# A change to a kernel

A Trainium2 kernel in raw Bass. Each change is traced through the code before it is run; then its result is given, and at the end why.

## The inputs

From the reference program:

~~~python
D_MODEL = 1024
BATCH = 1
SEQ = 256
DEPTH = 2
GRID_W = 64
CTX_LEN = 256
D_MIX = 1024
HEAD_DIM = 64
EPS = 1e-6
A_GROUPS = 4
A_WIDTH = A_GROUPS * HEAD_DIM
CHUNK = 128
B_HEADS = 8
B_KV_HEADS = 2
B_GROUP = B_HEADS // B_KV_HEADS
B_WIDTH = B_HEADS * HEAD_DIM
B_KV_WIDTH = B_KV_HEADS * HEAD_DIM
Q_BLOCK = 128
ATTN_SCALE = HEAD_DIM ** -0.5
ROPE_THETA = 10000.0
HALF_ROT = HEAD_DIM // 2
ROPE_FREQS = HALF_ROT // 2
C_HEADS = 4
C_WIDTH = C_HEADS * HEAD_DIM
M_CHUNK = 128
F_BIAS_LO = 3.0
F_BIAS_HI = 6.0
SPLIT_SIZES = (A_WIDTH, A_WIDTH, A_WIDTH,
               B_WIDTH, B_KV_WIDTH, B_KV_WIDTH, B_WIDTH,
               C_WIDTH, C_WIDTH, C_WIDTH, C_WIDTH, C_WIDTH, 4 * C_HEADS)
D_IN = 3 * A_WIDTH + 2 * B_WIDTH + 2 * B_KV_WIDTH + 5 * C_WIDTH + 4 * C_HEADS
N_MIXERS = 2
N_A_LAYERS = (DEPTH + 1) // 2
N_B_LAYERS = DEPTH // 2
ATTN_SCALE_2 = HEAD_DIM ** -0.5
A_DILATED = ((128, 1), (512, 4), (2048, 16))
A_N_GROUPS = 3
B_HEADS_2 = D_MODEL // HEAD_DIM
def setup_inputs(seed=0):
    out = dict(first_inputs(seed))
    for name, value in second_inputs(seed + 1).items():
        if name != "x":
            out[name + "_2"] = value
    return out
def setup_inputs(seed=0):
    import zlib
    import numpy as np
    out = dict(_drawn_inputs(seed))
    spreads = {}
    factors = {'b_ada': 4.506,
     'g_norm': 5.502,
     'b_s': 8.0,
     'g_q': 8.0,
     'g_k': 8.0,
     'g_head': 8.0,
     'norm_mix_2': 8.0,
     'norm_ffn_2': 4.813,
     'rel_bias_2': 4.696,
     'a_q_norm_2': 8.0,
     'a_k_norm_2': 8.0,
     'b_f_bias_2': 8.0,
     'b_q_norm_2': 8.0,
     'b_k_norm_2': 8.0,
     'router_group_b_2': 7.751,
     'router_expert_b_2': 8.0}
    for name, (base, spread) in spreads.items():
        noise = np.random.default_rng([zlib.crc32(name.encode()), seed]).standard_normal(out[name].shape)
        drawn = base * np.exp(spread * noise) if base else spread * noise
        out[name] = __import__('jax').numpy.asarray(drawn.astype(out[name].dtype))
    for name, factor in factors.items():
        out[name] = (out[name] * factor).astype(out[name].dtype)
    return out
~~~

## The kernel

This version passes the check below. Parts that the changes do not touch are left out, as marked.

~~~python
from contextlib import ExitStack
import numpy as np
import concourse.bass as bass
from concourse import mybir
F32 = mybir.dt.float32
F32R = mybir.dt.float32r
ALU = mybir.AluOpType
ACT = mybir.ActivationFunctionType
AX = mybir.AxisListType
D = 1024
KB = D // 128
T = 4
# ... lines 13 to 19 left out
D_IN = 3344
# ... lines 21 to 32 left out
CHUNKS = [(3072, 3344), (1024, 1536), (512, 1024), (0, 512), (2048, 2560), (2560, 3072), (1536, 2048)]
CTX_LAST = [(3328, 3344), (1280, 1536), None, None, (2304, 2560), (2560, 2816), None]
VC, VCC, VC2, VG, VNM, VNF, VBS = 0, 8, 16, 24, 40, 56, 72
NVA = 80
K_ID, K_J, K_U, K_L, K_MU, K_ML, K_ONE, K_COS, K_SIN, K_W4, K_EPS, K_D1, K_D2, K_D3, K_H, K_SIDES, K_SUM = \
    0, 128, 256, 384, 512, 640, 768, 896, 1024, 1152, 1156, 1157, 1165, 1168, 1192, 1208, 1210
# ... lines 39 to 46 stand in the diff
OUTPUTS_BLOCK1 = 6
SIDE_CHUNK = (6, 5)
def max_steps(group):
    t0, blocks, _ = group
    return [(t, a) for t in range(2) for a in range(2)] if blocks == 4 else [(None, a) for a in range(2)]
def ring_items():
    items = []
# ... lines 54 to 62 stand in the diff
        for kind, layer, c in MODS_BEHIND[0].get(n, ()):
            chunk(kind, layer, c * 512, c * 512 + 512)
        if n + 1 < len(CHUNKS):
            items.append(("win", 0, *CHUNKS[n + 1], 1))
    for c in MODS_DURING[0]:
        chunk("ada2", 0, c * 512, c * 512 + 512)
    for n in range(2):
        chunk("wout", 0, n * 512, n * 512 + 512)
    for n, (lo, hi) in enumerate(CHUNKS):
# ... lines 72 to 78 left out
    for half in range(2):
# ... lines 80 to 86 left out
    for half in range(2):
# ... lines 88 to 93 left out
    for half in range(2):
# ... lines 95 to 98 left out
def build(nc, A, out):
    es = ExitStack()
    with es:
# ... lines 102 to 106 left out
        X = sb("X", T * D).rearrange("p (t d) -> p t d", t=T)
        xt_at = nc.sbuf_base
        assert xt_at == ring_at + 4 * (RING * SLOT + T * D)
        XT = sb("XT", KB * 512).rearrange("p (k n) -> p k n", k=KB)
        p_at = nc.sbuf_base
        Pf = sb("P", T * D_IN)
        P = Pf.rearrange("p (t d) -> p t d", t=T)
        q_at = nc.sbuf_base
        Qf = sb("Q", 5120)
# ... lines 116 to 133 left out
        VA, VB, VD = sb("VA", NVA), sb("VB", 48), sb("VD", 96)
        vrows = Qf[:, 4000:4384]
        silu_c = sb("silu_c", 40)
        M1 = sb("M1", 96).rearrange("p (l s j) -> p l s j", l=2, s=2)
        M2 = sb("M2", 96).rearrange("p (l j) -> p l j", l=2)
        A1 = sb("A1", 32).rearrange("p (l s j) -> p l s j", l=2, s=2)
# ... lines 140 to 148 left out
        RELB = sb("RELB", 48, rows=33)
# ... lines 150 to 163 left out
        WL = split("WL", RING * SLOT, ring_at).rearrange("p (c n) -> p c n", c=RING)
        XH = split("XH", KB * 512, q_at).rearrange("p (k n) -> p k n", k=KB)
# ... lines 166 to 171 stand in the diff
        def bank(b, lo=0, hi=512):
            return ps[:, b * 512 + lo:b * 512 + hi]
# ... lines 174 to 183 left out
        ss, rstd = sm(4), sm(4)
# ... lines 185 to 200 left out
        def S(name):
            if name not in sem:
                sem[name] = es.enter_context(nc.semaphore(name))
            return sem[name]
        full = [S(f"slot_full_{i}") for i in range(RING)]
        hk_hi = [S(f"hk_hi_{i}") for i in range(6)]
        hk_lo = [S(f"hk_lo_{i}") for i in range(4)]
# ... lines 208 to 214 stand in the diff
                     "out_done", "chain_pool", "gf_in", "rel_in", "moe_dve", "vec_in", "ada_used", "ada_rows_sb", "ada_sums_done", "ada_cols0", "x_in_0", "x_in_1", "x_in_2", "x_in_3",
                     "bz_tanh", "bz_silu", "zm_exp", "b_hi", "b_lo", "b_used", "y_hi", "y_lo", "gains", "xt_hi", "xt_lo", "win_lo", "win_used",
# ... lines 217 to 222 left out
            def up(self, name, k=1):
                self.n[name] = self.n.get(name, 0) + k
                return self.n[name]
# ... lines 226 to 228 left out
        for it in items:
            flat += [it + item for item in MOE_ITEMS] if it[0] == "moe" else [it]
        index = {}
        for n, it in enumerate(flat):
# ... lines 233 to 238 left out
        for n, it in enumerate(flat):
# ... lines 240 to 256 left out
        for n, it in enumerate(flat):
# ... lines 258 to 290 left out
            elif kind in ("awout", "bwout"):
                if first:
                    released.append(("out_first", 1 + (kind == "bwout")))
                else:
                    outs += 3 if it[2] == 0 else 1
                    released.append(("outp", outs))
                continue
            else:
                released.append(("w_lo", 48 * it[1] + MOE_ITEMS.index(it[2:4]) + 1))
                continue
            released.append(("proj", units))
# ... lines 302 to 316 stand in the diff
            x, part = MOE_ITEMS[m]
# ... lines 318 to 320 left out
        GI = Pf[:, 13092:13096].bitcast(mybir.dt.int32)
# ... lines 322 to 327 left out
        def _(sp):
# ... lines 329 to 387 left out
            for t in LAT:
                sp.wait_ge(S("x_tile"), X_MOE[1] - 3 + t)
                sp.dma_start(out[0, (t - 2) * 128:(t - 1) * 128, :], X[:, t, :]).then_inc(S("out_done"), 16)
# ... lines 391 to 470 left out
        def pool_block2(pool):
            def table(part, v, dst, sem_):
                pair, g = v // 3, v % 3
                base = hankel[part, g, 16 * g + 2 * pair:16 * g + 2 * pair + 2, :]
# ... lines 475 to 480 stand in the diff
                table(0, v, HBH[:, v], hk_hi[v])
            for v in range(4):
                table(1, v, HBL[:, v], hk_lo[v])
            def out_low(kind, q):
                it, w, hi, lo = out_block(kind, q)
                pool.wait_ge(S("wo_hi"), 16 + q + 1)
                nc.gpsimd.tensor_tensor(lo, w, hi.bitcast(F32), ALU.subtract).then_inc(S("wo_lo"), 1)
# ... lines 488 to 499 left out
        def act_block2(act, c, link, norm, transposed_rows, evict, from_dve, rstd_small, exponentials, row_sums, row_logs, gate_rows_out, s_):
            def split_x(n, half):
                act.wait_ge(S("xt_act"), 4 * n + 2 * half - 2)
                act.wait_ge(S("xt_dve"), 4 * n + 2 * half - 2)
# ... lines 504 to 521 left out
            def qkv(item_kind, chunks, first, gain, beside=None):
                def high(n, k):
                    high_of(item_kind, chunks, first, n, k)
                def transposed(dst, col):
                    for t in range(2):
                        act.wait_ge(S("p2a"), c.up("p2a"))
                        s_.activation(dst[:, :, 128 * t:128 * t + 128],
                                      bank(4 + t).rearrange("p (a n) -> p a n", a=4), ACT.Identity,
                                      scale=G2[:, col:col + 1]).then_inc(S("a2p"), 1)
                def out(kind, dst, t):
                    if kind == "v":
                        evict(dst[:, t, :], lambda b: b)
                    else:
                        u = c.up("evict") - 1
                        act.wait_ge(S("proj"), u + 1)
                        s_.activation(PTf[:, 512 * t:512 * t + 512], bank(u % 4), ACT.Copy)
                        s_.activation(Ef[:, 512 * t:512 * t + 512], bank(u % 4), ACT.Square).then_inc(S("evict"), 1)
                act.wait_ge(S("pv"), c.at("units"))
                before = None
                for n, (kind, _, dst) in enumerate(chunks):
# ... lines 542 to 554 left out
                    before = (dst, gain + (kind == "k")) if kind != "v" else None
# ... lines 556 to 602 left out
            def root_of_squares(t):
                link(s_.activation(XS[:, t, :], X[:, t, :], ACT.Square, accum_out=ss[:, t:t + 1]))
                s_.activation(rstd[:, t:t + 1], ss[:, t:t + 1], ACT.Sqrt, scale=1.0 / D, bias=eps).then_inc(S("a2d"), 1)
# ... lines 606 to 609 left out
            def moe(i):
# ... lines 611 to 614 left out
                for k in range(0, KB, 2):
                    act.wait_ge(S("xs_T"), c.up("xs_T", 2) - 1)
                    s_.activation(XT[:, k, 256:512], bank(k, 256, 512), ACT.Identity, scale=A2[:, i, 1, k:k + 1]
                                  ).then_inc(S("xt_act"), 1)
# ... lines 619 to 628 left out
                def high(m):
                    item_ready(act, first + m)
                    if m == 2:
                        act.wait_ge(S("px"), 8 * i + 8)
                    if m >= CONV:
                        name, value = conv_used(i, m - CONV)
                        act.wait_ge(S(name), value)
                    s_.activation(WP[:, (m + 1) % CONV, 0], slot(first + m), ACT.Copy).then_inc(S("w_hi"), 1)
                def exponential(n):
                    from_dve()
                    s_.activation(R[:, 48:48 + n], R[:, 48:48 + n], ACT.Exp).then_inc(S("a2d"), 1)
                def sorted_tokens(half):
# ... lines 641 to 647 left out
                    s_.activation(XP[:, 0, ks], XT[:, ks, 0:256], ACT.Copy).then_inc(S("x_hi"), 1)
# ... lines 649 to 693 left out
        def dve_block2(dve, c, invert_rstd, link, to, tt, ts, from_act, from_pe, ada_ops, ada_cols, pending, mods, norm, row_max, split_max, columns_of, out_proj, v):
            def split_x(n, half):
                dve.wait_ge(S("y_hi"), 2 * n + half - 1)
                ks = slice(4 * half, 4 * half + 4)
                tt(YP[:, 1, ks], XR[:, ks], YP[:, 0, ks].bitcast(F32), ALU.subtract).then_inc(S("y_lo"), 1)
            def low_of(item_kind, chunks, first, n, k):
# ... lines 700 to 705 left out
                tt(b[:, 1], w, b[:, 0].bitcast(F32), ALU.subtract).then_inc(S("b_lo"), 1)
# ... lines 707 to 711 left out
            def qkv(item_kind, chunks, first, mod=None, beside={}):
                ops = iter(())
                def low(n, k):
                    low_of(item_kind, chunks, first, n, k)
                    next(ops, None)
                before = None
                for n in range(len(chunks) + 1):
                    if before in ("q", "k"):
                        for t in range(2):
                            dve.wait_ge(S("evict"), c.up("evict"))
# ... lines 722 to 752 left out
                    before = chunks[n][0]
# ... lines 754 to 764 left out
            def moe(i):
                for k in range(1, KB, 2):
                    dve.wait_ge(S("xs_T"), c.up("xs_T", 2))
                    ts(XT[:, k, 256:512], bank(k, 256, 512), A2[:, i, 1, k:k + 1], op0=ALU.mult).then_inc(S("xt_dve"), 1)
# ... lines 769 to 781 left out
                def low(m):
                    dve.wait_ge(S("w_hi"), 48 * i + m + 1)
                    b = WP[:, (m + 1) % CONV]
                    tt(b[:, 1], slot(first + m), b[:, 0].bitcast(F32), ALU.subtract).then_inc(S("w_lo"), 1)
# ... lines 786 to 1066 left out
        def pe_block2(pe, c, mm, tp, keep_warm, ada, norm_by_tile, unit, project, from_dve, head, max_rows_transposed, row_bank, gate_rows, out_proj, gate_sets):
# ... lines 1068 to 1072 left out
            def qkv(item_kind, chunks, first, x, mod=False, beside={}):
                before = None
# ... lines 1075 to 1078 left out
                for n in range(len(chunks)):
# ... lines 1080 to 1108 left out
                    before = chunks[n][0]
# ... lines 1110 to 1295 left out
            def dilated_attention(half):
# ... lines 1297 to 1319 left out
                def scores_of(u):
# ... lines 1321 to 1323 left out
                    b, shift = 2 * (u % 2), SHIFT3[:, p % 2]
                    blocks = ((0, 256, 0, 0), (256, 384, 1, 128)) if g == 0 else ((0, 128, 0, 0), (128, 256, 1, 128))
# ... lines 1326 to 1452 left out
            pe.wait_ge(S("mods_done"), 3)
# ... lines 1454 to 1488 left out
        XS = Pf[:, 0:T * D].rearrange("p (t d) -> p t d", t=T)
# ... lines 1490 to 1505 left out
        def _(pool):
            nc.gpsimd.memset(RELB[32:33, :], NEG).then_inc(S("chain_pool"), 1)
            pool.dma_start(RELB[0:32, :], A["rel_bias_2"]).then_inc(S("rel_in"), 16)
            pool.wait_ge(S("chain_pool"), 1)
            pool.wait_ge(S("const_in"), 16)
# ... lines 1511 to 1518 stand in the diff
                it, w, hi, _ = win_block(q)
                if q % 4 == 0:
                    item_ready(pool, it)
                if q >= 4:
                    name, value = win_block_used(q - 4)
                    pool.wait_ge(S(name), value)
                nc.gpsimd.tensor_copy(hi, w).then_inc(S("chain_pool"), 1)
                chained += 1
            high(0)
            for q in range(56):
# ... lines 1529 to 1532 left out
                nc.gpsimd.tensor_tensor(lo, w, hi.bitcast(F32), ALU.subtract).then_inc(S("win_lo"), 1)
            for l in range(2):
                tiles = slice(0, T) if l == 0 else slice(2, T)
                for half, w in enumerate((CQ, CV)):
                    pool.wait_ge(S("bz_tanh"), 2 * l + half + 1)
                    e, x = P[:, tiles, w:w + 256], P[:, tiles, BZ + 256 * half:BZ + 256 * half + 256]
                    nc.gpsimd.tensor_scalar(e, e, 0.5, 0.5, ALU.mult, ALU.add).then_inc(S("chain_pool"), 1)
# ... lines 1540 to 1550 left out
        def _(act):
            c = Count()
            s_ = nc.scalar
            def link(ins):
                ins.then_inc(S("chain_act"), 1)
                act.wait_ge(S("chain_act"), c.up("chain_act"))
# ... lines 1557 to 1575 left out
            act.dma_start(Pf[0:33, 5000:5000 + 3 * HANKEL], A["bucket_onehot"]).then_inc(S("oh_in"), 16)
            for t in range(T):
                act.dma_start(X[:, t, :], A["ctx" if t < 2 else "x"][0, (t % 2) * 128:(t % 2) * 128 + 128, :]
                              ).then_inc(S(f"x_in_{t}"), 16)
            assert n == 9, n
            act.wait_ge(S("vec_cols"), 1)
            s_.activation(silu_c[:, 0:24], VA[:, 0:24], ACT.Tanh, scale=0.5).then_inc(S("silu_e"), 1)
# ... lines 1583 to 1594 stand in the diff
                roots_ready()
                for t in tiles:
                    act.wait_ge(S("x_tile"), c.up("x_tile"))
                    link(s_.activation(XS[:, t, :], X[:, t, :], ACT.Square, accum_out=ss[:, t:t + 1]))
                    s_.activation(rstd[:, t:t + 1], ss[:, t:t + 1], ACT.Sqrt, scale=1.0 / D, bias=eps
                                  ).then_inc(S("a2d"), 1)
                    from_dve()
                    s_.activation(XS[:, t, :], X[:, t, :], ACT.Identity, scale=rstd[:, t:t + 1]
                                  ).then_inc(S("xs"), 1)
            def twice_normalized_rows():
                roots_ready()
                for t in LAT:
                    y = XS[:, t - 2, :]
                    act.wait_ge(S("x_tile"), c.up("x_tile"))
                    s_.activation(XS[:, t, :], X[:, t, :], ACT.Square, accum_out=ss[:, t:t + 1]).then_inc(S("a2d"), 1)
# ... lines 1610 to 1612 left out
                    s_.activation(rstd[:, t:t + 1], ss[:, t - 2:t - 1], ACT.Sqrt, scale=1.0 / D, bias=NM[:, t:t + 1]
                                  ).then_inc(S("a2d"), 1)
                    s_.activation(rstd[:, t - 2:t - 1], ss[:, t:t + 1], ACT.Sqrt, scale=1.0 / D, bias=eps
                                  ).then_inc(S("a2d"), 1)
                    from_dve()
                    s_.activation(XS[:, t, :], y, ACT.Identity, scale=rstd[:, t:t + 1]).then_inc(S("xs"), 1)
            def norm(tiles, scale, shift, mods=0, dst=None):
                normalized_rows(tiles)
                if mods:
                    act.wait_ge(S("mods_done"), mods)
                transposed_rows(tiles, scale, shift, dst)
# ... lines 1624 to 1634 stand in the diff
                def high(k):
# ... lines 1636 to 1652 stand in the diff
                s_.activation(dst, src(bank(u % 4)), ACT.Copy).then_inc(S("evict"), 1)
            def from_dve():
                act.wait_ge(S("d2a"), c.up("d2a"))
            def tanh(dst, src, scale=0.5):
                s_.activation(dst, src, ACT.Tanh, scale=scale).then_inc(S("a2d"), 1)
            def rstd_small(dst, src, n):
                from_dve()
                s_.activation(dst, src, ACT.Sqrt, scale=1.0 / n, bias=eps).then_inc(S("a2d"), 1)
# ... lines 1661 to 1669 left out
            def post(l, ci, L):
                if ci == 0:
                    from_dve()
                    link(s_.activation(BB[:, 0:32], BB[:, 0:32], ACT.Exp, scale=-1.0))
                    s_.activation(BB[:, 0:32], BB[:, 0:32], ACT.Ln, bias=ones[:, 0:1]).then_inc(S("a2d"), 1)
# ... lines 1675 to 1726 left out
            def block1(l):
# ... lines 1728 to 1748 left out
                act.wait_ge(S("evict"), c.at("evict"))
                for half, w in enumerate((CQ, CV)):
                    s_.activation(P[:, L[0]:T, w:w + 256], P[:, L[0]:T, BZ + 256 * half:BZ + 256 * half + 256],
                                  ACT.Tanh, scale=0.5).then_inc(S("bz_tanh"), 1)
# ... lines 1753 to 1774 left out
        def _(dve):
            c = Count()
            v = nc.vector
            def link(ins):
                ins.then_inc(S("chain_dve"), 1)
                dve.wait_ge(S("chain_dve"), c.up("chain_dve"))
            def to(name, ins):
                ins.then_inc(S(name), 1)
                dve.wait_ge(S(name), c.up(name))
            def tt(out_, a, b, op):
                return v.tensor_tensor(out_, a, b, op)
            def ts(out_, a, s1, s2=None, op0=ALU.mult, op1=ALU.add):
                return v.tensor_scalar(out_, a, s1, s2, op0, op1) if s2 is not None else \
                    v.tensor_scalar(out_, a, s1, None, op0)
            def from_act():
                dve.wait_ge(S("a2d"), c.up("a2d"))
            def from_pe():
                dve.wait_ge(S("p2d"), c.up("p2d"))
# ... lines 1793 to 1828 left out
            def ada(kind, l, ch):
# ... lines 1830 to 1845 left out
            def ada_copy(l, ch):
                a = ada_index(l, ch)
                dve.wait_ge(S("ada_used"), 2 * a + 2)
                to("ada_rows_sb", v.tensor_copy(ada_copy_at(a), ada_rows_at(a)))
            def ada_sums(flushes, chunks):
                dve.wait_ge(S("ada_cols0"), flushes)
                for l, ch in chunks:
                    ins = tt(M1[:, l, :, 4 * ch:4 * ch + 4], ada_cols_at(ada_index(l, ch)).rearrange("p (s j) -> p s j", s=2),
                             rows(VB[:, l * 24 + 4 * ch:l * 24 + 4 * ch + 4], 2), ALU.add)
                to("ada_sums_done", ins)
            def mods(kind, l):
                ada_cols()
                if kind == "ada":
                    for s in range(2):
                        ins = v.scalar_tensor_tensor(A1[:, l, s, :], M1[:, l, s, 8:16], 1.0,
                                                     VA[:, VG + 8 * l:VG + 8 * l + 8], ALU.add, ALU.mult)
                        if s == 0:
                            link(ins)
                else:
                    for s, (at, col) in enumerate(((VNM, 8), (VNF, 32))):
                        ins = v.scalar_tensor_tensor(A2[:, l, s, :], M2[:, l, col:col + 8], 1.0,
                                                     VA[:, at + 8 * l:at + 8 * l + 8], ALU.add, ALU.mult)
# ... lines 1868 to 1873 stand in the diff
                to("d2a", v.reciprocal(r_, r_))
# ... lines 1875 to 1898 stand in the diff
                to("d2a", v.memset(gtmp[:, 0:1], 0.0))
# ... lines 1900 to 1903 left out
                link(ts(x if sigmoid else e, e, 0.5, 0.5))
# ... lines 1905 to 1958 left out
                to("d2a", v.scalar_tensor_tensor(BB[:, 0:32], LF, -1.0, LF, ALU.mult, ALU.max))
# ... lines 1960 to 2016 left out
            def attention_block1(l, gate_exponents):
# ... lines 2018 to 2032 left out
                def shift(g):
# ... lines 2034 to 2098 left out
            def block1(l):
# ... lines 2100 to 2106 left out
                    to("d2p", v.tensor_copy(Ef[:, 0:512], bank(5)))
# ... lines 2108 to 2125 left out
                for k, (lo, hi) in enumerate(CHUNKS):
# ... lines 2127 to 2129 left out
                    if k == 6 and l == 1:
                        ada_cols()
                        to("d2p", v.memset(gtmp[:, 0:1], 0.0))
                    before = [[it[1:] for it in MODS_BEHIND[0].get(k - n, ())] if l == 0 else [] for n in (1, 2)]
                    for it in before[0]:
# ... lines 2135 to 2141 stand in the diff
                    if l == 0 and k == 0:
                        dve.wait_ge(S("rows_in"), 16 * ROWS_EARLY)
                        link(ts(GQK[:, :, 0:64], GQK[:, :, 0:64], 0.125))
                    if l == 0 and k == 5:
                        dve.wait_ge(S("rows_late"), 16 * ROWS_LATE)
                        to("gains", ts(G2[:, 0:4:2], G2[:, 0:4:2], 0.125))
# ... lines 2148 to 2267 left out
                    if n == 6 and l == 0:
                        head_sums(l, (0, 1))
# ... lines 2270 to 2287 stand in the diff
        @block.tensor
        def _(pe):
            c = Count()
            mm = nc.tensor.matmul
            def tp(o, i):
                n = i.shape[0]
                return nc.tensor.transpose(o, i, ident[0:n, 0:n])
# ... lines 2295 to 2298 left out
            tp(bank(6, 128, 224), vrows[0:96, 256:384]).then_inc(S("vec_T"), 1)
# ... lines 2300 to 2303 left out
            def ada(sides, to=None):
                a, n = c.up("ada") - 1, c.up("ada_dve")
                pe.wait_ge(S("dve_freed"), 2 * n)
                to = bank(6 + a % 2, 0, 8) if to is None else to
                for s in range(sides):
                    for j in range(4):
                        ins = mm(to[:, 4 * s + j:4 * s + j + 1], acc[:, n % 2, n // 2 % 2, 128 * j:128 * j + 128],
                                 ones[:, 0:1], start=True, stop=True)
# ... lines 2312 to 2317 stand in the diff
                    w = slot(n).rearrange("p (k n) -> p k n", k=4)
                    for k in range(4):
                        ins = mm(ada_rows_at(a)[32 * k:32 * k + 32, :], silu_c[:, 4 * half + k:4 * half + k + 32], w[:, k, :],
                                 start=(half == 0), stop=(half == 1))
                    ins.then_inc(S("ada_used"), 1)
            def ada_row_cols(chunks):
                flushes = c.up("flushes") - 1
                if flushes > 4:
                    pe.wait_ge(S("ada_sums_done"), flushes)
                for l, ch in chunks:
                    a = ada_index(l, ch)
                    pe.wait_ge(S("ada_rows_sb"), a + 1)
                    for j in range(4):
# ... lines 2331 to 2348 stand in the diff
                def warm_blocks(blocks):
                    for k in blocks:
                        keep_warm(1, k, 128, last)
                def transposes(t, blocks):
                    for k in blocks:
                        ins = tp(bank(k, 128 * t, 128 * t + 128), XS[:, t, 128 * k:128 * k + 128])
                        if t == tiles[-1]:
                            ins.then_inc(S("xs_T"), 1)
                for t in tiles[:-1]:
                    pe.wait_ge(S("xs"), c.up("xs"))
# ... lines 2359 to 2364 left out
                pe.wait_ge(S("xs"), c.up("xs"))
                transposes(tiles[-1], range(KB))
                if before_chunks:
                    pe.wait_ge(S("xt_act"), c.at("xt_act") + 1)
                    keep_warm(before_chunks, 0)
                pe.wait_ge(S("xt_act"), c.up("xt_act", 4))
                pe.wait_ge(S("xt_dve"), c.up("xt_dve", 4))
            def unit(fill):
                u = c.up("proj") - 1
                if u >= 4:
                    pe.wait_ge(S("evict"), u - 3)
                fill(bank(u % 4)).then_inc(S("proj"), 1)
# ... lines 2377 to 2386 left out
            def project_split(n, behind):
                w = CHUNKS[n][1] - CHUNKS[n][0]
                us = [c.up("proj") - 1 for _ in range(T)]
                for k in range(KB):
# ... lines 2391 to 2395 left out
                    for t in range(T):
                        if k == 0 and us[t] >= 4:
                            pe.wait_ge(S("evict"), us[t] - 3)
# ... lines 2399 to 2401 left out
                        ins = mm(b, XL[:, k, cols], hi, start=False, stop=(k == KB - 1))
                        if k == KB - 1:
# ... lines 2404 to 2411 stand in the diff
                return slice(64 * i, 64 * i + 64)
            def max_rows_transposed(at):
                pe.wait_ge(S("max_rows"), c.up("max_rows"))
                tp(bank(at, 0, 128), NH.rearrange("p i n -> p (i n)")).then_inc(S("max_T"), 1)
# ... lines 2416 to 2425 left out
            def attention_block1(l):
# ... lines 2427 to 2429 left out
                def step(n):
                    g, t, a = steps[n]
                    t0, blocks, kv = groups[g]
# ... lines 2433 to 2451 left out
                def values(u):
                    g, kb = units[u]
                    _, blocks, kv = groups[g]
# ... lines 2455 to 2498 left out
            def out_proj(kind, l, tiles, lhs, last_blocks=None):
                pe.wait_ge(S("evict"), c.at("proj"))
                for t in tiles:
                    for n in range(2):
# ... lines 2503 to 2507 left out
                        if last_blocks and u == outp0[0]:
                            project(b, t, its, 0, 512, 512, lhs=lhs, blocks=range(6))
                            last_blocks()
                            pe.wait_ge(S("evict"), c.at("proj"))
# ... lines 2512 to 2573 left out
                if l == 0:
                    keep_warm(1, 4)
# ... lines 2576 to 2585 stand in the diff
                    for d in range(2):
                        mm(bank(4, 16 * d, 16 * d + 16), tri[d], LF[:, 16 * d:16 * d + 16], start=True, stop=True)
                    mm(bank(4, 32, 64), ones, LF, start=True, stop=True).then_inc(S("p2d"), 1)
                    for g in range(4):
                        ins = tp(bank(5, 128 * g, 128 * g + 128), WS[:, l, g, :])
                    ins.then_inc(S("p2d"), 1)
                def columns_and_mixed_values():
                    from_dve(2)
                    tp(bank(4, 64, 192)[0:32, :], Z).then_inc(S("p2d"), 1)
# ... lines 2595 to 2598 left out
                    ins.then_inc(S("p2d"), 1)
                def largest():
                    from_dve()
                    tp(bank(4, 192, 224), zmax.to_broadcast([32, 128])).then_inc(S("p2d"), 1)
                behind = (sums_and_groups, columns_and_mixed_values, largest)
                for k, (lo, hi) in enumerate(CHUNKS):
# ... lines 2605 to 2607 left out
                    for t in range(T) if l == 1 else ():
                        r = (lo, hi) if (l == 0 or t >= 2) else CTX_LAST[k]
                        if r:
                            unit(lambda b: project(b, t, its, r[0] - lo, r[1] - lo, hi - lo))
# ... lines 2612 to 2618 stand in the diff
                    if l == 1 and k > 0:
                        ada(1)
                    if l == 1 and k == 6:
                        ada(1)
                def rows_of_z(n_, q):
# ... lines 2624 to 2628 left out
                    ins.then_inc(S("p2d"), 1)
# ... lines 2630 to 2648 left out
                if l == 0:
                    pe.wait_ge(S("evict"), c.at("proj"))
                    keep_warm(1, 0)
                from_dve(2)
                pe.wait_ge(S("evict"), c.at("proj"))
# ... lines 2654 to 2661 left out
                ins.then_inc(S("p2d"), 1)
                pe.wait_ge(S("num_used"), 8 * l + len(mlstm_units(l)))
                gate_rows([M1[:, l, s, 16:24] for s in range(gate_sets[0])])
                def y_blocks(kbs):
                    from_dve()
                    for kb in kbs:
                        unit(lambda b: [tp(b[:, 128 * t:128 * t + 128], P[:, t, YB[kb]:YB[kb] + 128]) for t in L][-1])
                if l == 1:
                    keep_warm(3, 7)
                y_blocks((0, 1))
                out_proj("wout", l, L, lambda kb, t: P[:, t, BQ + 128 * (kb - 2):BQ + 128 * (kb - 1)] if 2 <= kb < 6
# ... lines 2673 to 2693 stand in the diff
def constants():
    k = np.zeros((128, NK), np.float32)
# ... lines 2696 to 2706 left out
        for half, at in ((0, s // 64), (1, s % 64)):
# ... lines 2708 to 2752 left out
~~~

## The check

Each version is built for the chip and then run in the instruction-level simulator with its race detector on. The run must end, and the outputs must be finite and agree with the reference within bounds. A version can fail by a data race, a semaphore race, a deadlock, NaN or inf, wrong values, a read of memory that it has not written, or a refusal by the build. The simulator fills memory that was never written with NaN and refuses most reads of bytes that still belong to an earlier tile.

## Change 1, to the kernel above

~~~diff
--- before.py
+++ after.py
@@ -39,8 +39,9 @@
 NK = 1230
 HANKEL = 384
 DILATION = ((128, 1), (512, 4), (2048, 16))
-MODS_BEHIND = ({0: (('ada', 0, 4), ('ada', 0, 5)), 1: (('ada', 1, 0),), 2: (('ada', 1, 1), ('ada', 1, 2)), 3: (('ada', 1, 3),), 4: (('ada', 1, 4), ('ada', 1, 5))},
+MODS_BEHIND = ({1: (('ada', 0, 4), ('ada', 0, 5)), 2: (('ada', 1, 0), ('ada', 1, 1)), 3: (('ada', 1, 2), ('ada', 1, 3)), 4: (('ada', 1, 4), ('ada', 1, 5))},
                {0: (('ada2', 0, 3),), 1: (('ada2', 0, 4),), 2: (('ada2', 0, 5),), 3: (('ada2', 0, 6),), 4: (('ada2', 0, 7),), 5: (('ada2', 0, 8),), 6: (('ada2', 0, 9),)})
+FIRST_MODS = (0, 2, 1, 3)
 MODS_DURING = ((0, 1, 2), (10, 11))
 GROUPS = ([(2, 4, 0), (2, 4, 1), (0, 2, 0), (0, 2, 1)], [(2, 4, 0), (2, 4, 1)])
 UNITS_BLOCK1 = 20
@@ -54,9 +55,10 @@
     def chunk(kind, layer, lo, hi):
         for half in range(2):
             items.append((kind, layer, lo, hi, half))
-    for c in range(4):
-        chunk("ada", 0, c * 512, c * 512 + 512)
-    chunk("win", 0, *CHUNKS[0])
+    for half in range(2):
+        for c in FIRST_MODS[2 * half:2 * half + 2]:
+            chunk("ada", 0, c * 512, c * 512 + 512)
+        items.append(("win", 0, *CHUNKS[0], half))
     for n in range(len(CHUNKS)):
         if n + 1 < len(CHUNKS):
             items.append(("win", 0, *CHUNKS[n + 1], 0))
@@ -166,6 +168,7 @@
         XL = split("XL", KB * 512, xt_at).rearrange("p (k n) -> p k n", k=KB)
         YP = split("YP", 2 * KB * 256, xt_at).rearrange("p (s k n) -> p s k n", s=2, k=KB)
         PH = split("PH", 12288, p_at)
+        HK = [[Pf[0:48, 7000 + (3 * a + g) * HANKEL:7000 + (3 * a + g + 1) * HANKEL] for g in range(3)] for a in range(2)]
         OH = split("OH", 2048, x_at)
         ps = es.enter_context(nc.psum_tensor("ps", [128, 4096], F32))[:, :]
         hankel = nc.dram_tensor("hankel", [2, 3, 48, HANKEL], F32).ap()
@@ -208,7 +211,7 @@
         items = ring_items()
         for name in ("const_in", "rows_in", "rows_late", "x_in", "oh_in", "chain_dve", "chain_act", "pe_freed", "dve_freed",
                      "vec_T", "vec_cols", "silu_e", "silu_done", "ada_sums", "ada_cols", "mods_done",
-                     "sq_sum", "xs", "xs_T", "xt_act", "xt_dve", "proj", "evict", "a2d", "d2a", "p2d", "d2p",
+                     "sq_sum", "xs", "xs_T", "xs_dve", "mods_half", "xt_act", "xt_dve", "proj", "evict", "a2d", "d2a", "p2d", "d2p",
                      "p2a", "a2p", "row_scores", "row_max", "row_sum", "row_log", "max_rows", "max_T", "shift_rows", "scores", "probs",
                      "pv", "o_used", "xs_hi", "xs_lo", "w0_hi", "w0_lo", "rounded", "gate_rows", "gate_rows_sb", "yT", "yT_act", "yT_dve", "outp", "out_first", "wo_hi", "wo_lo", "wo_lo_dve", "o_hi", "o_lo", "hk_ps", "hk_sb", "hk_out", "hk_in",
                      "moe_gu", "moe_exp", "moe_hid", "moe_T", "moe_hT", "w_hi", "w_lo", "w_used", "h_lo", "x_hi", "x_lo",
@@ -302,15 +305,17 @@
         def used(n):
             r = released[n]
             return [(S(name), value) for name, value in (r if isinstance(r, list) else [r])]
-        ADA_ORDER = [(0, ch) for ch in range(4)] + [it[1:] for n in range(7) for it in MODS_BEHIND[0].get(n, ())]
+        ADA_ORDER = [(0, ch) for ch in FIRST_MODS] + [it[1:] for n in range(7) for it in MODS_BEHIND[0].get(n, ())]
         def ada_index(l, ch):
             return ADA_ORDER.index((l, ch))
         def ada_rows_at(a):
-            return bank(3 + a % 3) if a < 4 else bank(4 + a % 3)
+            return bank((0, 2, 4, 5)[a]) if a < 4 else bank(4 + a % 3)
         def ada_copy_at(a):
             return acc[:, a % 2, a // 2 % 2, :]
         def ada_cols_at(a):
-            return bank(7 - a % 2 if a < 4 else 7, 8 * a, 8 * a + 8)
+            return bank((1, 3, 4, 5)[a] if a < 4 else 7, 8 * a, 8 * a + 8)
+        def first_home(k):
+            return (4, 5, 6, 7, 6, 7, 4, 5)[k]
         def unit_moe(i, x, t):
             return 20 * i + MOE_UNITS.index((x, t)) + 1
         def conv_used(i, m):
@@ -475,6 +480,7 @@
                 cols = 256 if g == 0 else 128
                 src = bass.AP(tensor=base.tensor, offset=base.offset, ap=[[1, 128], [HANKEL, 2], [1, cols]])
                 pool.dma_start(dst[:, :, 0:cols], src.bitcast(F32R)).then_inc(sem_, 16)
+            pool.wait_ge(S("hk_out"), 16)
             pool.wait_ge(S("x_tile"), X_BLOCK1)
             nc.gpsimd.tensor_copy(jrev, K[:, K_J:K_J + 128]).then_inc(S("rounded"), 1)
             for v in range(6):
@@ -1511,8 +1517,7 @@
             nc.gpsimd.tensor_copy(ones_r, ones).then_inc(S("rounded"), 1)
             pool.wait_ge(S("hk_sb"), 1)
             pool.dma_start(hankel.rearrange("a g c j -> c (a g) j"),
-                           Qf[0:48, 0:6 * HANKEL].rearrange("c (g j) -> c g j", g=6)).then_inc(S("hk_out"), 16)
-            pool.wait_ge(S("hk_out"), 16)
+                           Pf[0:48, 7000:7000 + 6 * HANKEL].rearrange("c (g j) -> c g j", g=6)).then_inc(S("hk_out"), 16)
             chained = 1
             def high(q):
                 nonlocal chained
@@ -1583,12 +1588,13 @@
             def roots_ready():
                 link(s_.activation(warm, eps, ACT.Sqrt))
             def first_rows():
+                roots_ready()
                 for t in range(T):
                     act.wait_ge(S(f"x_in_{t}"), 16)
                     link(s_.activation(XS[:, t, :], X[:, t, :], ACT.Square, accum_out=ss[:, t:t + 1]))
                 s_.activation(rstd, ss, ACT.Sqrt, scale=1.0 / D, bias=eps).then_inc(S("a2d"), 1)
                 from_dve()
-                for t in range(T):
+                for t in (0, 1, 3):
                     s_.activation(XS[:, t, :], X[:, t, :], ACT.Identity, scale=rstd[:, t:t + 1]
                                   ).then_inc(S("xs"), 1)
             def normalized_rows(tiles):
@@ -1624,11 +1630,11 @@
             def transposed_rows(tiles, scale, shift, dst=None):
                 for k in range(0, KB, 2):
                     transposed_block(k, tiles, scale, shift, dst)
-            def transposed_block(k, tiles, scale, shift, dst=None):
+            def transposed_block(k, tiles, scale, shift, dst=None, home=lambda k: k):
                 act.wait_ge(S("xs_T"), c.up("xs_T", 2) - 1)
                 for s in ((0, 1) if len(tiles) == 4 else (0,)):
                     lo, hi = (256, 512) if s == 0 else (0, 256)
-                    ins = s_.activation(XT[:, k, lo:hi] if dst is None else dst[:, k, :], bank(k, lo, hi), ACT.Identity,
+                    ins = s_.activation(XT[:, k, lo:hi] if dst is None else dst[:, k, :], bank(home(k), lo, hi), ACT.Identity,
                                         scale=scale(s)[:, k:k + 1], bias=shift(s)[:, k:k + 1])
                 ins.then_inc(S("xt_act"), 1)
             def first_layer_rows(scale, shift):
@@ -1636,17 +1642,21 @@
                     act.wait_ge(S("xt_act" if k % 2 == 0 else "xt_dve"), k // 2 + 1)
                     s_.activation(XH[:, k], XT[:, k], ACT.Copy).then_inc(S("xt_hi"), 1)
                 first_rows()
+                act.wait_ge(S("mods_half"), 1)
+                transposed_block(0, range(T), scale, shift, home=first_home)
+                high(0)
+                transposed_block(2, range(T), scale, shift, home=first_home)
+                high(1)
+                high(2)
+                high(3)
                 act.wait_ge(S("mods_done"), 1)
-                transposed_block(0, range(T), scale, shift)
-                transposed_block(2, range(T), scale, shift)
+                transposed_block(4, range(T), scale, shift, home=first_home)
+                high(4)
+                high(5)
+                transposed_block(6, range(T), scale, shift, home=first_home)
+                high(6)
+                high(7)
                 act.wait_ge(S("hk_out"), 16)
-                high(0)
-                high(1)
-                for k in (2, 4, 6):
-                    if k + 2 < KB:
-                        transposed_block(k + 2, range(T), scale, shift)
-                    high(k)
-                    high(k + 1)
             def evict(dst, src):
                 u = c.up("evict") - 1
                 act.wait_ge(S("proj"), u + 1)
@@ -1868,6 +1878,11 @@
                         if s == 0:
                             link(ins)
                 to("mods_done", ins)
+            def first_mods(k):
+                for s in range(2):
+                    ins = v.scalar_tensor_tensor(A1[:, 0, s, k:k + 4], M1[:, 0, s, 8 + k:12 + k], 1.0,
+                                                 VA[:, VG + k:VG + k + 4], ALU.add, ALU.mult)
+                return ins
             def invert_rstd(tiles):
                 r_ = rstd[:, tiles[0]:tiles[-1] + 1]
                 from_act()
@@ -1875,24 +1890,30 @@
             def norm(tiles, scale, shift, dst=None):
                 for k in range(1, KB, 2):
                     transposed_block(k, tiles, scale, shift, dst)
-            def transposed_block(k, tiles, scale, shift, dst=None):
+            def transposed_block(k, tiles, scale, shift, dst=None, home=lambda k: k):
                 dve.wait_ge(S("xs_T"), c.up("xs_T", 2))
                 for s in ((0, 1) if len(tiles) == 4 else (0,)):
                     lo, hi = (256, 512) if s == 0 else (0, 256)
-                    ins = v.tensor_scalar(XT[:, k, lo:hi] if dst is None else dst[:, k, :], bank(k, lo, hi), scale(s)[:, k:k + 1],
+                    ins = v.tensor_scalar(XT[:, k, lo:hi] if dst is None else dst[:, k, :], bank(home(k), lo, hi), scale(s)[:, k:k + 1],
                                           shift(s)[:, k:k + 1], ALU.mult, ALU.add)
                 ins.then_inc(S("xt_dve"), 1)
             def first_layer_rows(scale, shift):
                 def low(k):
                     dve.wait_ge(S("xt_hi"), k + 1)
                     tt(XL[:, k], XT[:, k], XH[:, k].bitcast(F32), ALU.subtract).then_inc(S("xt_lo"), 1)
-                transposed_block(1, range(T), scale, shift)
-                transposed_block(3, range(T), scale, shift)
+                transposed_block(1, range(T), scale, shift, home=first_home)
                 low(0)
+                transposed_block(3, range(T), scale, shift, home=first_home)
                 low(1)
-                for k in (2, 4, 6):
-                    if k + 2 < KB:
-                        transposed_block(k + 3, range(T), scale, shift)
+                low(2)
+                ada_copy(0, 1)
+                low(3)
+                ada_sums(3, [(0, 1)])
+                ada_copy(0, 3)
+                ada_sums(4, [(0, 3)])
+                to("mods_done", first_mods(4))
+                for k in (4, 6):
+                    transposed_block(k + 1, range(T), scale, shift, home=first_home)
                     low(k)
                     low(k + 1)
             def silu_part(lo, hi, tiles, w, sigmoid=False):
@@ -2135,7 +2156,7 @@
                         ada_copy(*it)
                     dve.wait_ge(S("evict"), c.up("evict", units))
                     if before[1]:
-                        ada_sums(3 + k, before[1])
+                        ada_sums(2 + k, before[1])
                     if k == 6 and l == 0:
                         mods("ada", 1)
                         to("d2p", v.memset(gtmp[:, 0:1], 0.0))
@@ -2270,18 +2291,17 @@
             ada_copy(0, 0)
             for g in range(3):
                 dve.wait_ge(S("hk_ps"), g + 1)
-                hi, lo = (Qf[0:48, (3 * a + g) * HANKEL:(3 * a + g + 1) * HANKEL] for a in range(2))
-                link(v.tensor_copy(hi.bitcast(F32R), bank(g, 0, HANKEL)[0:48, :]))
-                ins = tt(lo.bitcast(F32R), bank(g, 0, HANKEL)[0:48, :], hi, ALU.subtract)
+                link(v.tensor_copy(HK[0][g].bitcast(F32R), bank(4 + g, 0, HANKEL)[0:48, :]))
+                ins = tt(HK[1][g].bitcast(F32R), bank(4 + g, 0, HANKEL)[0:48, :], HK[0][g], ALU.subtract)
                 if g < 2:
                     link(ins)
             to("hk_sb", ins)
             invert_rstd(range(T))
-            for ch in range(1, 4):
-                ada_copy(0, ch)
-                ada_sums(ch, [(0, ch - 1)])
-            ada_sums(4, [(0, 3)])
-            mods("ada", 0)
+            to("xs_dve", ts(XS[:, 2, :], X[:, 2, :], rstd[:, 2:3], op0=ALU.mult))
+            ada_sums(1, [(0, 0)])
+            ada_copy(0, 2)
+            ada_sums(2, [(0, 2)])
+            to("mods_half", first_mods(0))
             block1(0)
             block1(1)
             dve_block2(dve, c, invert_rstd, link, to, tt, ts, from_act, from_pe, ada_ops, ada_cols, pending, mods, norm, row_max, split_max, columns_of, out_proj, v)
@@ -2312,6 +2332,8 @@
                 ins.then_inc(S("ada_cols"), 1)
             def ada_rows(l, ch):
                 a = ada_index(l, ch)
+                if a >= 7:
+                    pe.wait_ge(S("ada_rows_sb"), a - 2)
                 for half in range(2):
                     n = index[("ada", l, 512 * ch, 512 * ch + 512, half)]
                     item_ready(pe, n)
@@ -2331,18 +2353,21 @@
                         ins = mm(ada_cols_at(a)[:, j:j + 5:4], ada_copy_at(a)[:, 128 * j:128 * j + 128],
                                  K[:, K_SIDES:K_SIDES + 2], start=True, stop=True)
                 ins.then_inc(S("ada_cols0"), 1)
-            def norm(tiles, blocks=range(KB)):
+            def first_transposes(blocks):
                 for k in blocks:
-                    for t in tiles:
-                        if k == 0:
+                    if k == 4:
+                        pe.wait_ge(S("xt_act"), 2)
+                    if k == 5:
+                        pe.wait_ge(S("xt_dve"), 2)
+                    if k >= 6:
+                        pe.wait_ge(S("ada_sums_done"), k - 3)
+                    for t in (0, 1, 2, 3):
+                        if k == 0 and t == 2:
+                            pe.wait_ge(S("xs_dve"), 1)
+                        elif k == 0:
                             pe.wait_ge(S("xs"), c.up("xs"))
-                        ins = tp(bank(k, 128 * t, 128 * t + 128), XS[:, t, 128 * k:128 * k + 128])
+                        ins = tp(bank(first_home(k), 128 * t, 128 * t + 128), XS[:, t, 128 * k:128 * k + 128])
                     ins.then_inc(S("xs_T"), 1)
-                if k == KB - 1:
-                    c.up("xt_act", 4)
-                    c.up("xt_dve", 4)
-                    pe.wait_ge(S("xt_act"), 2)
-                    pe.wait_ge(S("xt_dve"), 2)
             def norm_by_tile(tiles, before_sum=0, before_last=0, before_chunks=0):
                 complete = c.up("x_tile", len(tiles))
                 last = 128 * tiles[-1]
@@ -2404,8 +2429,23 @@
                             ins.then_inc(S("proj"), 1)
                     if k < KB - 1:
                         ins.then_inc(S("win_used"), 1)
+                    if n == 0:
+                        behind_first_block(k)
                     if n == SIDE_CHUNK[0] and k in (1, 3, 5):
                         behind[k // 2]()
+            def behind_first_block(k):
+                if k == 0:
+                    pe.wait_ge(S("xt_act"), 1)
+                    ada_rows(0, 1)
+                if k == 1:
+                    first_transposes((4, 5))
+                    ada_row_cols([(0, 1)])
+                    pe.wait_ge(S("xt_dve"), 1)
+                    ada_rows(0, 3)
+                if k == 2:
+                    ada_row_cols([(0, 3)])
+                if k == 3:
+                    first_transposes((6, 7))
             def from_dve(n=1):
                 pe.wait_ge(S("d2p"), c.up("d2p", n))
             def head(i):
@@ -2576,10 +2616,8 @@
             def block1(l):
                 L = list(range(T)) if l == 0 else list(LAT)
                 n = len(L)
-                pe.wait_ge(S("mods_done"), l + 1)
-                if l == 0:
-                    norm(range(T), range(6, KB))
-                else:
+                if l == 1:
+                    pe.wait_ge(S("mods_done"), l + 1)
                     norm_by_tile(range(T), before_last=5, before_chunks=3)
                 def sums_and_groups():
                     from_dve()
@@ -2612,7 +2650,7 @@
                         if k == SIDE_CHUNK[1] and t >= 1:
                             behind[t - 1]()
                     if l == 0:
-                        if k > 1:
+                        if k > 2:
                             ada_row_cols([it[1:] for it in MODS_BEHIND[0][k - 2]])
                         for it in MODS_BEHIND[0].get(k, ()):
                             ada_rows(*it[1:])
@@ -2673,21 +2711,19 @@
                          else XT[:, kb, 128 * t:128 * t + 128], lambda: y_blocks((6, 7)))
             pe.wait_ge(S("silu_done"), 1)
             ada_rows(0, 0)
-            ada_rows(0, 1)
             pe.wait_ge(S("oh_in"), 16)
             pe.wait_ge(S("rel_in"), 16)
             pe.wait_ge(S("chain_pool"), 1)
             for g in range(3):
-                mm(bank(g, 0, HANKEL)[0:48, :], RELB[0:33, :], Pf[0:33, 5000 + g * HANKEL:5000 + (g + 1) * HANKEL],
+                mm(bank(4 + g, 0, HANKEL)[0:48, :], RELB[0:33, :], Pf[0:33, 5000 + g * HANKEL:5000 + (g + 1) * HANKEL],
                    start=True, stop=True).then_inc(S("hk_ps"), 1)
             ada_row_cols([(0, 0)])
-            for ch in (2, 3):
-                ada_rows(0, ch)
-                ada_row_cols([(0, ch - 1)])
+            ada_rows(0, 2)
+            ada_row_cols([(0, 2)])
             pe.wait_ge(S("hk_sb"), 1)
-            norm(range(T), range(3))
-            ada_row_cols([(0, 3)])
-            norm(range(T), range(3, 6))
+            first_transposes(range(4))
+            c.up("xt_act", 4)
+            c.up("xt_dve", 4)
             block1(0)
             block1(1)
             pe_block2(pe, c, mm, tp, keep_warm, ada, norm_by_tile, unit, project, from_dve, head, max_rows_transposed, row_bank, gate_rows, out_proj, gate_sets)
~~~

### Trace

1. The hunks, in order.
 - `MODS_BEHIND`, `FIRST_MODS`: modulation chunks move from 0..4 to 1..4; the first four run 0, 2, 1, 3.
 - `ring_items`: ring order ada 0, ada 2, win half 0, ada 1, ada 3, win half 1.
 - `HK`: six [48, 384] views at Pf 7000..9304, formerly in Qf.
 - Semaphores `xs_dve`, `mods_half` added.
 - `ada_rows_at` uses banks 0, 2, 4, 5; `ada_cols_at` banks 1, 3, 4, 5; `first_home` = 4, 5, 6, 7, 6, 7, 4, 5.
 - Pool's `hk_out` wait moves to block 2.
 - ACT: `roots_ready` early, XS tiles 0, 1, 3 only, interleaved `high`, `hk_out` wait last.
 - DVE: `first_mods` halves, XS tile 2, interleaved `low`, copies and sums; `ada_sums(2 + k)`.
 - PE: `first_transposes`, `behind_first_block`, a wait for a >= 7, `k > 2`, hankel products in banks 4..6.

2. Ring. Indices: ada 0 = 0, 1; ada 2 = 2, 3; win half 0 = 4; ada 1 = 5, 6; ada 3 = 7, 8; win half 1 = 9. PE consumes in that order: `ada_rows(0, 0)`, `ada_rows(0, 2)`, win blocks, `ada_rows(0, 1)` behind k=0, `ada_rows(0, 3)` behind k=1, half 1 from k=4. Could item 8 wait for the slot of item 4, which PE has not finished at k=1? That needs a ring of 4. The old order already put four ada items between chunk 1's half 0 and half 1, and used them behind chunk 0, before any use of chunk 1. With four slots the last of them would have waited for chunk 1's half 0, so the passing kernel implies at least 5. With 5, item 8 waits for item 3, used before the projection. Item 9 then waits for item 4 at the same distance of 5 as before. The release table is left out, but it counts in item order, which equals `ADA_ORDER`.

3. HK in Pf. XS is Pf 0:4096; the one-hot is 5000..6152; HK is 7000..9304, disjoint from both. DVE writes hi with `link`, then lo; the last is `to("hk_sb", ins)`; Pool waits `hk_sb` before its DMA. Who overwrites those bytes? Chunk 1 of P at t=2 is 6688+1024 = 7712, inside HK. Evictions are on ACT, after `act.wait_ge(S("hk_out"), 16)` at the end of `first_layer_rows`. The DRAM tensor is read by `table`, after the new `pool.wait_ge(S("hk_out"), 16)`. The early `high(k)` writes XH in Q, where HK no longer lies. XH[7] reaches 4096 and touches `vrows` from 4000, but ACT waited `vec_cols`, and `high(7)` comes after `mods_done`.

4. Early PSUM. `ada_rows(0, 0)` writes bank 0. Hankel writes banks 4, 5, 6. Bank 6 also held the vector transposes, `tp(bank(6, 128, 224), ...)`. Has DVE drained all of them before the g=2 product? PE waits `silu_done`, which follows `silu_e`, which follows `vec_cols`. The lines that copy VB and VD out are left out; if a copy came after the instruction that signals `silu_done`, this would be exposed. Nothing printed shows that. Chunk 0 columns go to bank 1, chunk 2 rows to bank 2, its columns to bank 3.

5. Counts there. DVE: `ada_copy(0,0)` waits `ada_used` 2; `ada_sums(1)` waits `ada_cols0` 1; `ada_copy(0,2)` has a=1 and waits 4; `ada_sums(2)` waits 2. PE's flushes wait `ada_rows_sb` 1 and 2. M1 columns 0:4 and 8:12 are now filled; `first_mods(0)` reads 8:12 and writes A1 0:4, exactly what blocks 0..3 need. `first_mods` lacks the `link` of `mods` between its two sides. The sides write disjoint bytes, and the Trainium skill's PSUM page states that the VectorE queue is strict FIFO; the last one signals, as in `transposed_block`, where two sides share one increment. The following same-engine reads come after the wait inside `to`.

6. Tile 2. `to("xs_dve", ts(XS[:, 2, :], X[:, 2, :], rstd[:, 2:3], op0=ALU.mult))` runs after `invert_rstd` waited for `a2d`; that increment follows ACT's linked Squares and its `x_in` waits. The reciprocal passed through `to`, so the pointer scalar is fresh. PE at k=0: t=0 waits `xs` 1, t=1 `xs` 2, t=2 `xs_dve` 1, t=3 `xs` 3. ACT makes three increments, and later `c.up("xs")` values continue from 3 on both sides. The SBUF operands are legal. `roots_ready` reads `eps`; the vector transposes needed `ident` from the same constant tile, and ACT has waited `vec_cols`.

7. Chunk 0, PE trip by trip. The first transposes go to banks 4..7 after `hk_sb`.
 - k=0: projection into banks 0..3. Their old readers were DVE copies and sums before `mods_half`, hence before any XH or XL. Then `xt_act` >= 1 frees bank 4 for `ada_rows(0, 1)`.
 - k=1: transposes 4 and 5 into banks 6 and 7 after `xt_act` 2 and `xt_dve` 2, the readers of blocks 2 and 3. `ada_row_cols([(0, 1)])` waits `ada_rows_sb` 3, so bank 4 has been read before columns 16:24 are written. `xt_dve` >= 1 frees bank 5 for `ada_rows(0, 3)`.
 - k=2: columns of chunk 3 after `ada_rows_sb` 4.
 - k=3: transposes 6 and 7 into banks 4 and 5 after `ada_sums_done` 3 and 4.
 The open accumulations in banks 0..3 share no bank with these starts, so no start flag clears their bits.

8. Is there a cycle? DVE: block 1, low 0, block 3, low 1, low 2, copy a=2 (`ada_used` 6, from k=0), low 3, sums 3 (`ada_cols0` 3, from k=1), copy a=3 (`ada_used` 8, from k=1), sums 4 (from k=2), `mods_done`. PE's k=1 wait for copy a=2 needs only lows 0..2 and ACT's highs 0..2. PE's k=2 wait for copy a=3 needs low 3 and sums 3, both possible by then. ACT's highs 0..3 need `xt_act` and `xt_dve` 2, before its `mods_done` wait. Afterwards block 4 needs `xs_T` 5 and block 5 needs 6, both from k=1. Block 6 needs 7 and block 7 needs 8, from k=3. High 5 needs `xt_dve` 3, which DVE gives before low 4. PE k=4 then gets low 4. No cycle.

9. Later modulations: a=4, 5 behind chunk 1, 6, 7 behind 2, 8, 9 behind 3, 10, 11 behind 4. Rows use banks 5, 6, 4, 5, 6, 4, 5, 6. The new wait `a - 2` gives 5 for a=7: copy a=4 has read bank 5; DVE makes it at k=2 before its evict wait. For a=11 it is 9: copy a=8, at DVE k=4. For a=4..6 the earlier readers were the blocks with homes 5, 6 and 4, finished before chunk 0 completed.

10. Flushes: PE at k=3 makes flush 5, k=6 flush 8; DVE waits `2 + k` = 5 at k=3 and 8 at k=6. The `flushes > 4` test first waits at k=4 for `ada_sums_done` 5, made at DVE k=3. Copy slots repeat every four: copy a=8 at DVE k=4 follows the `ada_cols0` 5 wait at k=3, so columns 4 and 5 were consumed; a=10 follows 6 in the same way. At DVE k=6 `mods("ada", 1)` has layer 1 chunks 0..3 from k=4 and k=5. `mods_done` then reaches 2, as PE waits for l=1. The skipped `ada_cols()` in the first `mods` appears to have had nothing pending.

11. Forecast: no printed line leads to a failure. The riskiest new access is the reuse of banks 4 and 5 inside chunk 0, closed by `pe.wait_ge(S("ada_sums_done"), k - 3)` together with the `xt_act` and `xt_dve` waits. The remaining doubt is bank 6 against the vector copies, whose lines are left out. A pass is expected.

Verdict before the run: it passes the check (chance of passing: 79 in 100).

### Result

The version passed the check. It also gave the right result on a Trainium2 chip.

## Why change 1 passed

A near version read memory that it had not written, or went out of bounds:

~~~text
RuntimeError: Attempt to read data for sbuf tensor P (id: 9) accessed memory that's potentially conflicting with
  - PH_60 (line 125, 
~~~

From that version to this one:

~~~diff
--- before.py
+++ after.py
@@ -169,5 +169,5 @@
         YP = split("YP", 2 * KB * 256, xt_at).rearrange("p (s k n) -> p s k n", s=2, k=KB)
         PH = split("PH", 12288, p_at)
-        HK = [[PH[0:48, 7000 + (3 * a + g) * HANKEL:7000 + (3 * a + g + 1) * HANKEL] for g in range(3)] for a in range(2)]
+        HK = [[Pf[0:48, 7000 + (3 * a + g) * HANKEL:7000 + (3 * a + g + 1) * HANKEL] for g in range(3)] for a in range(2)]
         OH = split("OH", 2048, x_at)
         ps = es.enter_context(nc.psum_tensor("ps", [128, 4096], F32))[:, :]
@@ -2292,6 +2292,6 @@
             for g in range(3):
                 dve.wait_ge(S("hk_ps"), g + 1)
-                link(v.tensor_copy(HK[0][g], bank(4 + g, 0, HANKEL)[0:48, :]))
-                ins = tt(HK[1][g], bank(4 + g, 0, HANKEL)[0:48, :], HK[0][g].bitcast(F32), ALU.subtract)
+                link(v.tensor_copy(HK[0][g].bitcast(F32R), bank(4 + g, 0, HANKEL)[0:48, :]))
+                ins = tt(HK[1][g].bitcast(F32R), bank(4 + g, 0, HANKEL)[0:48, :], HK[0][g], ALU.subtract)
                 if g < 2:
                     link(ins)
~~~

The place that broke in the near version was the new home of the hankel staging rows. The change moves them from `Qf` into the bytes of P, at `Pf[0:48, 7000 + ...]`, columns 7000 to 9304 on 48 partitions. Those bytes have more than one name, among them `Pf`, and `PH = split("PH", 12288, p_at)`, which starts at the same address.

The near version built `HK` from `PH`. Its run stopped on a read of tensor P that "accessed memory that's potentially conflicting with" `PH_60`. The message, cut short as printed, does not name the reading instruction; likely it is Pool's `pool.dma_start(hankel...)`, which reads `Pf[0:48, 7000:7000 + 6 * HANKEL]`, the very bytes DVE had written as `PH`.

The passing version writes through `HK = [[Pf[0:48, ...` and puts the rounding type on the operand instead: `HK[0][g].bitcast(F32R)`. Writer and reader now share one name. The rule, that most reads under one tensor's name of bytes written under another's are refused, comes from the message and the check's text.

Order is kept by `to("hk_sb", ins)` before Pool's DMA, and by `act.wait_ge(S("hk_out"), 16)` at the end of `first_layer_rows`, before ACT's evictions into P.

The trace in hindsight. The forecast was right. Step 3 decided the HK question: it placed HK at 7000 to 9304, clear of XS and the one-hot, with the `hk_sb` and `hk_out` waits. It checked addresses and order but never said that writer and reader both use the `Pf` name, which is what the near version got wrong; step 11 ranked bank reuse as the riskiest instead. Step 2 inferred a ring of at least 5 from the old order, since the ring size and release table are left out. Step 4's doubt about bank 6 and the vector copies rested on left-out lines; the clean run with the race detector settles it for the simulator. Step 10's "appears to have had nothing pending" was a guess.

To carry over. When a scratch buffer moves into bytes that carry two tensor names, check that every writer and reader, the DMA included, goes through the same name, as well as that addresses and waits are right.
